# A change to a kernel

A Trainium2 kernel in Tile for eight cores. Each change is traced through the code before it is run; then its result is given, and at the end why.

## The inputs

From the reference program:

~~~python
D_MODEL = 1024
BATCH = 1
SEQ = 256
DEPTH = 2
CHUNK = 64
N_A_LAYERS = max(1, DEPTH // 2)
N_B_LAYERS = DEPTH - N_A_LAYERS
GLA_HEADS = 4
GLA_DK = D_MODEL // 2 // GLA_HEADS
GLA_DV = D_MODEL // GLA_HEADS
GLA_GATE_RANK = 16
GLA_GATE_TAU = 16.0
GLA_HK = GLA_HEADS * GLA_DK
GLA_HV = GLA_HEADS * GLA_DV
GLA_IN = 2 * GLA_HK + 2 * GLA_HV + GLA_GATE_RANK
DIFF_HEADS = 8
DIFF_DH = D_MODEL // (2 * DIFF_HEADS)
DIFF_DV = 2 * DIFF_DH
DIFF_QK = DIFF_HEADS * DIFF_DH
Q_BLOCK = 128
REL_BUCKETS = 32
REL_MAX_DIST = 128
MOE_GROUPS = 4
MOE_EXPERTS_PER_GROUP = 4
MOE_EXPERTS = MOE_GROUPS * MOE_EXPERTS_PER_GROUP
MOE_TOPK = 2
MOE_FF = D_MODEL // 2
DEEPNORM_ALPHA = (2.0 * DEPTH) ** 0.25
DEEPNORM_BETA = (8.0 * DEPTH) ** -0.25
LN_EPS = 1e-5
NEG_INF = -1e30
kernel_name = 'hybrid_gla_diffattn_hmoe_yoco'
_drawn_inputs = setup_float32
def setup_float32(seed: int = 0) -> dict:
    key = jax.random.key(0)
    ks = jax.random.split(key, 24)
    def nrm(k, shape, scale):
        return jax.random.normal(k, shape, jnp.float32) * scale
    D = D_MODEL
    return {
        'x': nrm(ks[0], (BATCH, SEQ, D), 1.0),
        'a_w_in': nrm(ks[1], (N_A_LAYERS, D, GLA_IN), D ** -0.5),
        'a_w_gate2': nrm(ks[2], (N_A_LAYERS, GLA_GATE_RANK, GLA_HK), GLA_GATE_RANK ** -0.5),
        'a_b_gate': nrm(ks[3], (N_A_LAYERS, GLA_HK), 0.1),
        'a_g_norm': 1.0 + nrm(ks[4], (N_A_LAYERS, GLA_HV), 0.02),
        'a_w_out': nrm(ks[5], (N_A_LAYERS, GLA_HV, D), GLA_HV ** -0.5 * DEEPNORM_BETA),
        'kv_w': nrm(ks[6], (D, 2 * DIFF_QK + DIFF_HEADS * DIFF_DV), D ** -0.5),
        'b_w_q': nrm(ks[7], (N_B_LAYERS, D, 2 * DIFF_QK), D ** -0.5),
        'b_lam_q1': nrm(ks[8], (N_B_LAYERS, DIFF_DH), 0.1),
        'b_lam_k1': nrm(ks[9], (N_B_LAYERS, DIFF_DH), 0.1),
        'b_lam_q2': nrm(ks[10], (N_B_LAYERS, DIFF_DH), 0.1),
        'b_lam_k2': nrm(ks[11], (N_B_LAYERS, DIFF_DH), 0.1),
        'b_g_sub': 1.0 + nrm(ks[12], (N_B_LAYERS, DIFF_DV), 0.02),
        'b_w_out': nrm(ks[13], (N_B_LAYERS, DIFF_HEADS * DIFF_DV, D), (DIFF_HEADS * DIFF_DV) ** -0.5 * DEEPNORM_BETA),
        'rel_table': nrm(ks[14], (REL_BUCKETS, DIFF_HEADS), 0.2),
        'moe_w_group': nrm(ks[15], (DEPTH, D, MOE_GROUPS), D ** -0.5),
        'moe_b_group': nrm(ks[16], (DEPTH, MOE_GROUPS), 0.01),
        'moe_w_router': nrm(ks[17], (DEPTH, D, MOE_EXPERTS), D ** -0.5),
        'moe_b_router': nrm(ks[18], (DEPTH, MOE_GROUPS, MOE_EXPERTS_PER_GROUP), 0.01),
        'moe_w_gate': nrm(ks[19], (DEPTH, MOE_EXPERTS, D, MOE_FF), D ** -0.5),
        'moe_w_up': nrm(ks[20], (DEPTH, MOE_EXPERTS, D, MOE_FF), D ** -0.5),
        'moe_w_down': nrm(ks[21], (DEPTH, MOE_EXPERTS, MOE_FF, D), MOE_FF ** -0.5 * DEEPNORM_BETA),
        'ln_g': 1.0 + nrm(ks[22], (DEPTH, 2, D), 0.02),
        'ln_b': nrm(ks[23], (DEPTH, 2, D), 0.02),
    }
def setup_float32(seed=0):
    import zlib
    import numpy as np
    out = dict(_drawn_inputs(seed))
    spreads = {}
    factors = {'a_b_gate': 4.601,
     'a_g_norm': 7.799,
     'b_lam_k1': 8.0,
     'b_lam_q2': 8.0,
     'b_g_sub': 8.0,
     'moe_b_group': 7.457,
     'moe_b_router': 7.872}
    for name, (base, spread) in spreads.items():
        noise = np.random.default_rng([zlib.crc32(name.encode()), seed]).standard_normal(out[name].shape)
        drawn = base * np.exp(spread * noise) if base else spread * noise
        out[name] = jnp.asarray(drawn.astype(out[name].dtype))
    for name, factor in factors.items():
        out[name] = (out[name] * factor).astype(out[name].dtype)
    return out
def setup_inputs():
    return {k: jnp.asarray(v).astype(jnp.bfloat16) for k, v in setup_float32(0).items()}
~~~

## The kernel

This version passes the check below. Parts that the changes do not touch are left out, as marked.

~~~python
import math
import numpy as np
import concourse.bass as bass
from concourse import mybir
BF = mybir.dt.bfloat16
F32 = mybir.dt.float32
I32 = mybir.dt.int32
ALU = mybir.AluOpType
ACT = mybir.ActivationFunctionType
AX = mybir.AxisListType
G = [list(range(8))]
R8 = ("core_a", "core_b", "hbm")
# ... lines 13 to 15 left out
LAMBDA_INIT = 0.8 - 0.6 * math.exp(-0.3)
# ... lines 17 to 29 left out
def rel_bucket_of(rel):
# ... lines 31 to 35 left out
    for i, edge in enumerate(BUCKET_EDGES):
        if n >= edge:
            large = 9 + i
    return base + min(large, 15)
BUCKET_EDGES = (12, 16, 23, 32, 46, 64, 91)
C_ID, C_TRI, C_PRE, C_IOTA, C_CH, C_PM, C_U, C_END = 0, 128, 256, 384, 672, 680, 808, 872
B_E, B_SJ, B_END = 0, 384, 512
def const_block():
    c = np.zeros((128, C_END), np.float32)
    p = np.arange(128)
    c[:, C_ID:C_ID + 128] = np.eye(128)
    c[:, C_TRI:C_TRI + 128] = (p[:, None] > p[None, :]) & (p[:, None] // 64 == p[None, :] // 64)
    c[:, C_PRE:C_PRE + 128] = p[:, None] <= p[None, :]
    slot = np.arange(288) + 1
    c[:, C_IOTA:C_IOTA + 288] = np.where(slot <= 256, slot, 512)[None, :]
    c[:, C_CH:C_CH + 2] = p[:, None] // 64 == np.arange(2)[None, :]
    c[p, C_PM + ((p // 16) % 4) * 32 + (p // 64) * 16 + p % 16] = 1.0
    for u in range(2):
        c[p, C_U + u * 32 + u * 16 + p % 16] = 1.0
    return c
def short_block():
    c = np.zeros((32, B_END), np.float32)
    for idx in range(383):
        c[rel_bucket_of(idx - 255), B_E + idx] = 1.0
    p = np.arange(128)
    c[(p // 16) % 4, B_SJ + p] = 1.0
    return c
def sel_block():
    p = np.arange(128)
    key = (p // 64) * 16 + p % 16
    return (key[:, None] == key[None, :]).astype(np.float32) / 1024.0
def kernel(tc, ins, outs):
    import ml_dtypes
    nc = tc.nc
    out = outs[0]
    pid_s = nc.sync.partition_id()
    pid_v = nc.vector.partition_id()
    pid_g = nc.gpsimd.partition_id()
    head = nc.sync.snap(pid_s // 2)
    cst_d = nc.inline_tensor(const_block().astype(ml_dtypes.bfloat16), name="cst_d")
    sht_d = nc.inline_tensor(short_block().astype(ml_dtypes.bfloat16), name="sht_d")
    sel_d = nc.inline_tensor(sel_block(), name="sel_d")
    sync_dep = mybir.DependencyInfo(mybir.DependencyClass.Sync, mybir.DependencyReason.DATA)
    from contextlib import ExitStack
    with ExitStack() as es:
        sb = es.enter_context(tc.sbuf_pool(name="sb", bufs=1))
        wk_ = es.enter_context(tc.sbuf_pool(name="wk", bufs=2))
        ps = es.enter_context(tc.psum_pool(name="ps", bufs=8))
        dr = es.enter_context(tc.tile_pool(name="dr", bufs=1, space=bass.MemoryType.DRAM))
        def bank(dt=F32, cols=512):
            return ps.tile([128, cols], dt, name="bank", tag="bank")
        def T(name, shape, dt=BF):
# ... lines 88 to 95 stand in the diff
            dma(out=x_sb[:, t, :], in_=ins["x"][0, t * 128:(t + 1) * 128, :])
        cst = T("cst", [128, C_END])
        nc.scalar.dma_start(out=cst[:], in_=cst_d[:, :])
        ident = cst[:, C_ID:C_ID + 128]
        w_in = ins["a_w_in"][0].rearrange("(k p) f -> p k f", p=128)
        wlr = T("wlr", [128, 8, 16])
        dma(out=wlr[:], in_=w_in[:, :, 3072:3088])
        wk = T("wk_w", [128, 8, 128])
        dma(out=wk[:], in_=w_in[:, :, bass.ds(head * 128 + 512, 128)])
        wv = T("wv_w", [128, 8, 256])
        dma(out=wv[:], in_=w_in[:, :, bass.ds(head * 256 + 1024, 256)])
        wr = T("wr_w", [128, 8, 128])
        dma(out=wr[:], in_=w_in[:, :, bass.ds(pid_s * 128 + 2048, 128)])
        wq = T("wq_w", [128, 8, 128])
        dma(out=wq[:], in_=w_in[:, :, bass.ds(head * 128, 128)])
        wo = [T(f"wo{l}", [128, 1024]) for l in range(2)]
        dma(out=wo[0][:], in_=ins["a_w_out"][0])
        gdma = nc.gpsimd.dma_start
# ... lines 114 to 133 stand in the diff
        for i, n in enumerate(("b_lam_q1", "b_lam_k1", "b_lam_q2", "b_lam_k2")):
# ... lines 135 to 143 stand in the diff
            dma(after, out=rw[:, l, :, 4:20], in_=ins["moe_w_router"][l].rearrange("(k c) e -> c k e", c=128))
        ewg = [[T(f"ewg{l}{e}", [128, 8, 512]) for e in range(2)] for l in range(2)]
        ewu = [[T(f"ewu{l}{e}", [128, 8, 512]) for e in range(2)] for l in range(2)]
        ewd = [[T(f"ewd{l}{e}", [128, 4, 1024]) for e in range(2)] for l in range(2)]
        def moe_pieces(l):
            out_ = []
            for e in range(2):
                for dst, n in ((ewg[l][e], "moe_w_gate"), (ewu[l][e], "moe_w_up")):
                    src = ins[n][l, e].rearrange("(k p) f -> p k f", p=128)
                    for h in range(2):
                        out_.append((dst[:, h * 4:(h + 1) * 4, :], src[:, h * 4:(h + 1) * 4, :]))
            for e in range(2):
                src = ins["moe_w_down"][l, e].rearrange("(k p) f -> p k f", p=128)
                for h in range(2):
                    out_.append((ewd[l][e][:, h * 2:(h + 1) * 2, :], src[:, h * 2:(h + 1) * 2, :]))
            return out_
        pieces = [moe_pieces(l) for l in range(2)]
        def load_pieces(l, n, after=None):
            for _ in range(n):
                dst, src = pieces[l].pop(0)
# ... lines 164 to 179 stand in the diff
        onesq2 = T("onesq2", [128, 128])
        nc.vector.memset(onesq2[:], 1.0 / 128.0)
        copy_rr = [0]
# ... lines 183 to 202 stand in the diff
            for k in range(8):
                nc.tensor.transpose(pt[:, k * 128:(k + 1) * 128], x_sb[:, t, k * 128:(k + 1) * 128], ident)
            for hf in range(2):
                evac(xT[:, hf * 4:hf * 4 + 4, t * 128:(t + 1) * 128],
                     pt[:, hf * 512:(hf + 1) * 512].rearrange("p (k t) -> p k t", k=4))
        lrT = T("lrT", [17, 256])
        nc.vector.memset(lrT[:], 1.0)
        p0 = bank()
        for k in range(8):
            mm(p0[0:16, 0:256], lhsT=wlr[:, k, :], rhs=xT[:, k, :], start=(k == 0), stop=(k == 7))
        nc.vector.tensor_copy(lrT[0:16, :], p0[0:16, 0:256])
# ... lines 214 to 250 stand in the diff
        rt = T("rt", [128, 256], F32)
# ... lines 252 to 257 stand in the diff
        Sb = T("Sb", [128, 4, 256])
        for c in range(4):
            t, lo = c // 2, (c % 2) * 64
            sp = bank()
            mm(sp[:, 0:256], lhsT=kd[lo:lo + 64, t * 128:(t + 1) * 128], rhs=vs[lo:lo + 64, t, :], start=True, stop=True)
            if c == 0:
                nc.vector.tensor_copy(S[:, c, :], sp[:, 0:256])
            else:
                nc.vector.scalar_tensor_tensor(S[:, c, :], S[:, c - 1, :], dec[:, c:c + 1], sp[:, 0:256], op0=ALU.mult, op1=ALU.add)
            nc.scalar.copy(Sb[:, c, :], S[:, c, :])
        op_ = bank()
        for c in range(4):
            for hf in range(2):
                mm(op_[:, hf * 256 + c * 64:hf * 256 + c * 64 + 64], lhsT=Sb[:, c, hf * 128:(hf + 1) * 128],
                   rhs=qT[:, c * 64:(c + 1) * 64], start=True, stop=True)
        osq = T("osq", [128, 512])
        nc.scalar.activation(osq[:], op_[:], ACT.Square)
        half = nc.vector.snap(pid_v % 2)
        og = T("og", [128, 256])
        nc.vector.scalar_tensor_tensor(og[:], op_[:, bass.ds(half * 256, 256)], gnh[:, 0:1], sr[:], op0=ALU.mult, op1=ALU.mult)
        rstd = T("rstd", [128, 2], F32)
        rsd = T("rsd", [128, 2], F32)
        def rms(nh, ones):
            b = bank()
            for t in range(2):
                for hf in range(nh):
                    mm(b[:, t:t + 1], lhsT=osq[:, hf * 256 + t * 128:hf * 256 + t * 128 + 128], rhs=ones[:, 0:1],
                       start=(hf == 0), stop=(hf == nh - 1))
            nc.scalar.activation(rsd[:], b[:, 0:2], ACT.Sqrt, bias=eps_t[:])
            nc.vector.reciprocal(rstd[:], rsd[:])
        rms(2, onesq)
        ybuf = T("ybuf", [128, 2, 1024])
        recv = T("recv", [128, 2, 1024])
        def outproj(og_t, w):
            for t in range(2):
                for hf in range(2):
                    b = bank()
# ... lines 295 to 313 stand in the diff
                    n += cc.remote_dma_broadcast_einops(
                        recv[:, t, :], ybuf[:, t, :], remote_sem=cc.sems[0],
                        rearrange="R (S i) f -> S (R i) f", sizes=dict(S=8, i=16))
                cc.wait_inc(cc.sems[0], n, acquire=[recv[:]])
            for u in range(2):
                for g in range(4):
                    c0 = (g % 2) * 512 + u * 256
                    mm(b[g * 32:(g + 1) * 32, 0:256], lhsT=cst[:, C_U + u * 32:C_U + u * 32 + 32],
                       rhs=recv[:, g // 2, c0:c0 + 256], start=False, stop=(u == 1), tile_position=(0, g * 32))
            return b
        hb = T("hb", [128, 256])
        h32 = T("h32", [128, 256], F32)
        zf = T("zf", [128, 256], F32)
        zu = T("zu", [128, 256], F32)
        zs = T("zs", [128, 256], F32)
        st2 = T("st2", [128, 2], F32)
        lnt = T("lnt", [128, 4], F32)
        def owner_ln(i, b):
            z = b[:, 0:256]
            nc.scalar.activation(zs[:], z, ACT.Square, accum_out=st2[:, 1:2])
# ... lines 334 to 347 stand in the diff
        def transpose_h():
# ... lines 349 to 358 stand in the diff
            for j in range(4):
                for hf in range(2):
                    k = j * 2 + hf
                    mm(b[0:32, 0:20], lhsT=hT[:, hf, j * 32:(j + 1) * 32],
                       rhs=rw[:, l, k, :], start=False, stop=(k == 7))
            gm = wk_.tile([32, 8], F32, name="gm")
            ngm, gs, rg, nm, es_, rs = (gm[:, k:k + 1] for k in range(6))
            nc.vector.tensor_reduce(ngm, b[0:32, 0:4], axis=AX.X, op=ALU.max, negate=True)
            ge = wk_.tile([32, 4], F32, name="ge")
            nc.scalar.activation(ge[:], b[0:32, 0:4], ACT.Exp, bias=ngm, accum_out=gs)
            pen = wk_.tile([32, 4], F32, name="pen")
            nc.vector.tensor_scalar(pen[:], b[0:32, 0:4], ngm, 1e30, op0=ALU.add, op1=ALU.mult)
            em = wk_.tile([32, 16], F32, name="em")
            nc.vector.tensor_tensor(em[:].rearrange("p (g e) -> p g e", g=4), b[0:32, 4:20].rearrange("p (g e) -> p g e", g=4),
                                    pen[:].unsqueeze(2).to_broadcast([32, 4, 4]), op=ALU.add)
            nc.vector.tensor_reduce(nm, em[:], axis=AX.X, op=ALU.max, negate=True)
            m8 = wk_.tile([32, 8], F32, name="m8")
            nc.vector.max(m8[:], em[:])
            nc.vector.reciprocal(rg, gs)
            ex = wk_.tile([32, 16], F32, name="ex")
            nc.scalar.activation(ex[:], em[:], ACT.Exp, bias=nm)
# ... lines 380 to 387 stand in the diff
                    n += cc.remote_dma_broadcast_einops(
                        hall[:, t, :], hb[t * 64:(t + 1) * 64, :], remote_sem=cc.sems[0],
# ... lines 390 to 395 stand in the diff
                    rearrange="R (t i) (S e) -> S (R i) t e", sizes=dict(S=8, t=2, i=16, e=2))
                cc.wait_inc(cc.sems[0], n, acquire=[hall[:]])
                cc.wait_inc(cc.sems[1], m, acquire=[w2[:]])
        iota = cst[:, C_IOTA:C_IOTA + 288]
        posm = T("posm", [128, 4], F32)
        w2h = T("w2h", [128, 4], F32)
        P_ = T("P_", [128, 2, 2 * 96])
        Pw = T("Pw", [128, 2, 2 * 96])
        PwT = T("PwT", [128, 2, 256])
        xe = xT
        hd = T("hd", [128, 2, 4, 96])
        tg = T("tg", [128, 2, 384], F32)
        tu = T("tu", [128, 2, 384], F32)
# ... lines 409 to 414 stand in the diff
            it = iota[:, r * C:(r + 1) * C]
            Pv = P_[:, :, 0:2 * C]
            Pwv = Pw[:, :, 0:2 * C]
            for t in range(2):
                nc.vector.tensor_tensor(Pv[:, t, :].rearrange("p (e s) -> p e s", e=2), it.unsqueeze(1).to_broadcast([128, 2, C]),
                                        posm[:, 2 * t:2 * t + 2].unsqueeze(2).to_broadcast([128, 2, C]), op=ALU.is_equal)
                nc.gpsimd.tensor_tensor(Pwv[:, t, :].rearrange("p (e s) -> p e s", e=2), Pv[:, t, :].rearrange("p (e s) -> p e s", e=2),
                                        w2h[:, 2 * t:2 * t + 2].unsqueeze(2).to_broadcast([128, 2, C]), op=ALU.mult)
            kb = 512 // (2 * C)
            for q in range(8 // kb):
                b = bank()
                for kk in range(kb):
                    k = q * kb + kk
                    for t in range(2):
                        mm(b[:, kk * 2 * C:(kk + 1) * 2 * C], lhsT=hall[:, t, k * 128:(k + 1) * 128],
                           rhs=Pv[:, t, :], start=(t == 0), stop=(t == 1))
                evac(xe[:, q * kb:(q + 1) * kb, 0:2 * C], b[:, 0:kb * 2 * C].rearrange("p (k s) -> p k s", k=kb))
            for e in range(2):
                gb = []
                for w in (ewg[l][e], ewu[l][e]):
                    b = bank()
                    for m in range(4):
                        for k in range(8):
                            mm(b[:, m * C:(m + 1) * C], lhsT=w[:, k, m * 128:(m + 1) * 128], rhs=xe[:, k, e * C:(e + 1) * C],
                               start=(k == 0), stop=(k == 7))
                    gb.append(b[:, 0:4 * C])
                tgv, tuv = tg[:, e, 0:4 * C], tu[:, e, 0:4 * C]
                nc.scalar.activation(tgv, gb[0], ACT.Tanh, scale=0.5)
                nc.vector.scalar_tensor_tensor(tuv, tgv, 1.0, gb[0], op0=ALU.add, op1=ALU.mult)
                nc.vector.tensor_tensor(hd[:, e, :, 0:C], tuv.rearrange("p (m s) -> p m s", m=4),
                                        gb[1].rearrange("p (m s) -> p m s", m=4), op=ALU.mult)
                if e == 0:
                    b = bank(BF, 1024)
                    if two:
                        for t in range(2):
                            nc.tensor.transpose(b[:, t * 128:(t + 1) * 128], Pwv[:, t, :], ident)
                        nc.scalar.copy(PwT[:, 0, :], b[:, 0:256])
                    else:
                        for ee in range(2):
                            for t in range(2):
                                nc.tensor.transpose(b[0:C, ee * 256 + t * 128:ee * 256 + (t + 1) * 128], Pwv[:, t, ee * C:(ee + 1) * C], ident)
                        nc.scalar.copy(PwT[0:C, :, :].rearrange("p e t -> p (e t)"), b[0:C, 0:512])
            if two:
                for hf in range(2):
                    b = bank()
                    for m in range(4):
                        for e in range(2):
                            mm(b[e * 64:(e + 1) * 64, :], lhsT=hd[:, e, m, 0:C], rhs=ewd[l][e][:, m, hf * 512:(hf + 1) * 512],
                               start=(m == 0), stop=(m == 3))
                    evac(ye[:, 0, hf * 512:(hf + 1) * 512], b[:])
            else:
                for e in range(2):
                    for hf in range(2):
                        b = bank()
                        for m in range(4):
                            mm(b[0:C, :], lhsT=hd[:, e, m, 0:C], rhs=ewd[l][e][:, m, hf * 512:(hf + 1) * 512],
                               start=(m == 0), stop=(m == 3))
                        evac(ye[0:C, e, hf * 512:(hf + 1) * 512], b[0:C, :])
            for t in range(2):
                for hf in range(2):
                    b = bank()
                    cols = slice(hf * 512, (hf + 1) * 512)
                    if two:
                        mm(b[:], lhsT=PwT[:, 0, t * 128:(t + 1) * 128], rhs=ye[:, 0, cols], start=True, stop=True)
                    else:
                        for e in range(2):
# ... lines 481 to 487 stand in the diff
            C = CAPS[l]
            w2f = w2[:].rearrange("p t e -> p (t e)")
            mask = wk_.tile([128, 4], BF, name="mask")
            nc.vector.tensor_scalar(mask[:], w2f, 0.0, None, op0=ALU.is_gt)
            nc.vector.tensor_scalar(w2h[:], w2f, 0.5, None, op0=ALU.mult)
# ... lines 493 to 506 stand in the diff
                with tc.If(n > r * C):
                    moe_round(l, r)
# ... lines 509 to 556 stand in the diff
            n = cc.remote_dma_broadcast_einops(hTa[:], hT[:].rearrange("p h t -> p (h t)"), remote_sem=cc.sems[0], repeat="R p f -> S p R f")
            cc.wait_inc(cc.sems[0], n, acquire=[hTa[:]])
        hv = hTa[:].rearrange("p r (h j t i) -> p h j t r i", h=2, t=2, j=4)
        def hblk(k):
            return hv[:, k % 2, k // 2]
        qkb = []
        for which in range(2):
            b = bank()
            for k in range(8):
                mm(b[:, 0:256], lhsT=wqk[:, k, 2 * which:2 * which + 2, :], rhs=hblk(k), start=(k == 0), stop=(k == 7))
            qkb.append(b)
# ... lines 568 to 575 stand in the diff
            mm(b[:, 0:256], lhsT=wav[:, k, :], rhs=hblk(k), start=(k == 0), stop=(k == 7))
        vT = T("vT", [128, 256])
        nc.scalar.copy(vT[:], b[:, 0:256])
        b = bank(BF, 1024)
        for t in range(2):
# ... lines 581 to 625 stand in the diff
            ns = [cc.remote_dma_broadcast_einops(
                hall[:, t, :], hb[t * 64:(t + 1) * 64, :], remote_sem=cc.sems[t],
                repeat="R (j i) f -> S (R i) (j f)", sizes=dict(j=4, i=16, f=256)) for t in range(2)]
            for t in range(2):
                cc.wait_inc(cc.sems[t], ns[t], acquire=[hall[:, t, :]])
        for t in range(2):
            nc.sync.dma_start(out=ov[t], in_=hall[:, t, :])
~~~

## The check

Each version is built for the chip and then run in the instruction-level simulator with its race detector on. The run must end, and the outputs must be finite and agree with the reference within bounds. A version can fail by a data race, a semaphore race, a deadlock, NaN or inf, wrong values, a read of memory that it has not written, or a refusal by the build. The simulator fills memory that was never written with NaN and refuses most reads of bytes that still belong to an earlier tile. Tile gives a tile its slot at its first write; tiles of one tag take their slots in the order in which the code first writes them, while other ready work may be reordered; a deadlock over slots is found when the kernel is built.

## Change 1, to the kernel above

~~~diff
--- before.py
+++ after.py
@@ -88,8 +88,8 @@
             return sb.tile(shape, dt, name=name)
         def dma(after=None, **kw):
             d = nc.sync.dma_start(**kw)
-            if after is not None:
-                tc.add_manual_dep(d.ins, after.ins.name, sync_dep)
+            for g in after or ():
+                tc.add_manual_dep(d.ins, g.ins.name, sync_dep)
             return d
         x_sb = T("x_sb", [128, 2, 1024])
         for t in range(2):
@@ -114,20 +114,23 @@
         wg2 = T("wg2", [17, 128])
         gdma(out=wg2[0:16, :], in_=ins["a_w_gate2"][0])
         gdma(out=wg2[16:17, :], in_=ins["a_b_gate"][:, :])
+        lnp = T("lnp", [4, 2, 4, 256])
+        for i, n in enumerate(("ln_g", "ln_b")):
+            gdma(out=lnp[:, i, :, :], in_=ins[n][:, :, :].rearrange("l s (j f) -> j (l s) f", j=4))
+        sht = T("sht", [32, B_END])
+        gdma(out=sht[:], in_=sht_d[:, :])
         gn = T("gn", [128, 1])
         gdma(out=gn[:], in_=ins["a_g_norm"][:, :].rearrange("o p -> p o"))
+        sel = T("sel", [128, 128], F32)
+        gdma(out=sel[:], in_=sel_d[:, :])
         xo = T("xo", [128, 256])
         for t in range(2):
             for j in range(4):
                 gdma(out=xo[t * 64 + j * 16:t * 64 + j * 16 + 16, :],
                      in_=ins["x"][0, bass.ds(pid_g * 16 + t * 128, 16), j * 256:(j + 1) * 256])
-        sht = T("sht", [32, B_END])
-        gdma(out=sht[:], in_=sht_d[:, :])
-        sel = T("sel", [128, 128], F32)
-        gdma(out=sel[:], in_=sel_d[:, :])
-        lnp = T("lnp", [4, 2, 4, 256])
-        for i, n in enumerate(("ln_g", "ln_b")):
-            gdma(out=lnp[:, i, :, :], in_=ins[n][:, :, :].rearrange("l s (j f) -> j (l s) f", j=4))
+        rb = T("rb", [1, 2, 20])
+        gdma(out=rb[:, :, 0:4], in_=ins["moe_b_group"][:, :].unsqueeze(0))
+        gdma(out=rb[:, :, 4:20], in_=ins["moe_b_router"][:, :, :].rearrange("l g e -> l (g e)").unsqueeze(0))
         tcol = T("tcol", [32, 1])
         gdma(out=tcol[:], in_=ins["rel_table"][:, :])
         lamv = T("lamv", [128, 4, 64])
@@ -135,9 +138,6 @@
             gdma(out=lamv[:, i, :], in_=ins[n][:, :].to_broadcast([128, 64]))
         gsub = T("gsub", [128, 1])
         gdma(out=gsub[:], in_=ins["b_g_sub"][:, :].rearrange("o p -> p o"))
-        rb = T("rb", [1, 2, 20])
-        gdma(out=rb[:, :, 0:4], in_=ins["moe_b_group"][:, :].unsqueeze(0))
-        gdma(out=rb[:, :, 4:20], in_=ins["moe_b_router"][:, :, :].rearrange("l g e -> l (g e)").unsqueeze(0))
         rw = T("rw", [128, 2, 8, 20])
         def load_rw(l, after=None):
             dma(after, out=rw[:, l, :, 0:4], in_=ins["moe_w_group"][l].rearrange("(k c) e -> c k e", c=128))
@@ -164,16 +164,17 @@
                 dma(after, out=dst, in_=src)
         wqk = T("wqk", [128, 8, 4, 64])
         wav = T("wav", [128, 8, 128])
-        def load_attn(after=None):
-            kvw = ins["kv_w"][:, :].rearrange("(k p) f -> p k f", p=128)
-            qw = ins["b_w_q"][0].rearrange("(k p) f -> p k f", p=128)
+        kvw = ins["kv_w"][:, :].rearrange("(k p) f -> p k f", p=128)
+        qw = ins["b_w_q"][0].rearrange("(k p) f -> p k f", p=128)
+        def load_attn_qk(after=None):
             for i, (src, base) in enumerate(((qw, 0), (qw, 512), (kvw, 0), (kvw, 512))):
                 dma(after, out=wqk[:, :, i, :], in_=src[:, :, bass.ds(pid_s * 64 + base, 64)])
+        def load_attn_v(after=None):
             dma(after, out=wav[:], in_=kvw[:, :, bass.ds(pid_s * 128 + 1024, 128)])
             dma(after, out=wo[1][:], in_=ins["b_w_out"][0])
         load_rw(0)
-        load_pieces(0, 4)
-        ones_bf = T("ones_bf", [128, 128])
+        load_pieces(0, 3)
+        ones_bf = T("ones_bf", [128, 512])
         nc.vector.memset(ones_bf[:], 1.0)
         onesq = T("onesq", [128, 128])
         nc.vector.memset(onesq[:], 1.0 / 256.0)
@@ -183,20 +184,26 @@
         def evac(dst, src):
             copy_rr[0] ^= 1
             if copy_rr[0]:
-                nc.vector.tensor_copy(dst, src)
-            else:
-                nc.scalar.copy(dst, src)
+                return nc.vector.tensor_copy(dst, src)
+            return nc.scalar.copy(dst, src)
         mm = nc.tensor.matmul
         eps_t = T("eps_t", [128, 1], F32)
         nc.vector.memset(eps_t[:], EPS)
         scr = T("scr", [128, 1], F32)
         pinned = tc.keep_in_program_order
-        def table(f):
-            pinned(nc.scalar.activation(scr[:], eps_t[:], f))
+        order_dep = mybir.DependencyInfo(mybir.DependencyClass.NoSync, mybir.DependencyReason.DATA)
+        def table(f, behind=None):
+            a = nc.scalar.activation(scr[:], eps_t[:], f)
+            if behind is None:
+                pinned(a)
+            else:
+                tc.add_manual_dep(a.ins, behind.ins.name, order_dep)
         def warm(n):
             b = bank()
             for _ in range(n):
-                pinned(mm(b[:], lhsT=ident, rhs=cst[:, 0:512], start=True, stop=True))
+                pinned(mm(b[:], lhsT=ones_bf[:, 0:128], rhs=ones_bf[:], start=True, stop=True))
+        table(ACT.Softplus)
+        warm(7)
         xT = T("xT", [128, 8, 256])
         for t in range(2):
             pt = bank(BF, 1024)
@@ -214,37 +221,35 @@
         zp = bank()
         for t in range(2):
             mm(zp[:, t * 128:(t + 1) * 128], lhsT=lrT[:, t * 128:(t + 1) * 128], rhs=wg2[:], start=True, stop=True)
-        za = T("za", [128, 256], F32)
-        nc.scalar.activation(za[:], zp[:, 0:256], ACT.Abs)
-        nc.scalar.activation(za[:], za[:], ACT.Exp, scale=-1.0)
-        zl = T("zl", [128, 256], F32)
-        nc.scalar.activation(zl[:], za[:], ACT.Ln, bias=1.0)
         la = T("la", [128, 256])
-        nc.vector.scalar_tensor_tensor(la[:], zp[:, 0:256], 0.0, zl[:], op0=ALU.min, op1=ALU.subtract)
+        sp_ = nc.scalar.activation(la[:], zp[:, 0:256], ACT.Softplus, scale=-1.0)
+        table(ACT.Exp, sp_)
+        kd = T("kd", [128, 256])
+        kp = bank()
+        for t in range(2):
+            for k in range(8):
+                mm(kp[:, t * 128:(t + 1) * 128], lhsT=xT[:, k, t * 128:(t + 1) * 128], rhs=wk[:, k, :], start=(k == 0), stop=(k == 7))
+        vs = T("vs", [128, 2, 256])
+        vp = bank()
+        for t in range(2):
+            for k in range(8):
+                mm(vp[:, t * 256:(t + 1) * 256], lhsT=xT[:, k, t * 128:(t + 1) * 128], rhs=wv[:, k, :], start=(k == 0), stop=(k == 7))
+        nc.scalar.copy(vs[:].rearrange("p t v -> p (t v)"), vp[:])
         cp = bank()
         for t in range(2):
             mm(cp[:, t * 128:(t + 1) * 128], lhsT=cst[:, C_TRI:C_TRI + 128], rhs=la[:, t * 128:(t + 1) * 128], start=True, stop=True)
             mm(cp[:, 256 + 2 * t:258 + 2 * t], lhsT=la[:, t * 128:(t + 1) * 128], rhs=cst[:, C_CH:C_CH + 2], start=True, stop=True)
         ek = T("ek", [128, 260], F32)
-        nc.scalar.activation(ek[:], cp[:, 0:260], ACT.Exp, scale=1.0 / 16.0)
+        nc.scalar.activation(ek[:], cp[:, 0:260], ACT.Exp, scale=-1.0 / 16.0)
         dec = ek[:, 256:260]
-        kd = T("kd", [128, 256])
-        kp = bank()
-        for t in range(2):
-            for k in range(8):
-                mm(kp[:, t * 128:(t + 1) * 128], lhsT=xT[:, k, t * 128:(t + 1) * 128], rhs=wk[:, k, :], start=(k == 0), stop=(k == 7))
         nc.vector.tensor_tensor(kd[:], kp[:, 0:256], ek[:, 0:256], op=ALU.mult)
-        vs = T("vs", [128, 2, 256])
-        vp = bank()
-        for t in range(2):
-            for k in range(8):
-                mm(vp[:, t * 256:(t + 1) * 256], lhsT=xT[:, k, t * 128:(t + 1) * 128], rhs=wv[:, k, :], start=(k == 0), stop=(k == 7))
-        nc.scalar.copy(vs[:].rearrange("p t v -> p (t v)"), vp[:])
-        qT = T("qT", [128, 256])
-        qp = bank()
-        for k in range(8):
-            mm(qp[:, 0:256], lhsT=wq[:, k, :], rhs=xT[:, k, :], start=(k == 0), stop=(k == 7))
-        nc.scalar.mul(qT[:], qp[:, 0:256], 128.0 ** -0.5)
+        lng = T("lng", [128, 4, 256])
+        lnb = T("lnb", [128, 4, 256])
+        for i, dst in enumerate((lng, lnb)):
+            for hf in range(2):
+                b = bank()
+                pinned(mm(b[:], lhsT=sht[0:4, B_SJ:B_SJ + 128], rhs=lnp[:, i, hf * 2:hf * 2 + 2, :], start=True, stop=True))
+                pinned(evac(dst[:, hf * 2:hf * 2 + 2, :].rearrange("p a f -> p (a f)"), b[:]))
         rp = bank()
         for k in range(8):
             mm(rp[:, 0:256], lhsT=wr[:, k, :], rhs=xT[:, k, :], start=(k == 0), stop=(k == 7))
@@ -252,6 +257,11 @@
         nc.scalar.activation(rt[:], rp[:, 0:256], ACT.Tanh, scale=0.5)
         sr = T("sr", [128, 256], F32)
         nc.vector.scalar_tensor_tensor(sr[:], rt[:], 1.0, rp[:, 0:256], op0=ALU.add, op1=ALU.mult)
+        qT = T("qT", [128, 256])
+        qp = bank()
+        for k in range(8):
+            mm(qp[:, 0:256], lhsT=wq[:, k, :], rhs=xT[:, k, :], start=(k == 0), stop=(k == 7))
+        nc.scalar.mul(qT[:], qp[:, 0:256], 128.0 ** -0.5)
         gnh = T("gnh", [128, 1], F32)
         nc.scalar.mul(gnh[:], gn[:], 0.5)
         S = T("S", [128, 4, 256], F32)
@@ -295,19 +305,19 @@
                     mm(b[:], lhsT=og_t[:, t * 128:(t + 1) * 128], rhs=w[:, hf * 512:(hf + 1) * 512], start=True, stop=True)
                     dst = ybuf[:, t, hf * 512:(hf + 1) * 512]
                     if hf == 0:
-                        nc.vector.tensor_scalar(dst, b[:], rstd[:, t:t + 1], None, op0=ALU.mult)
+                        v_ = nc.vector.tensor_scalar(dst, b[:], rstd[:, t:t + 1], None, op0=ALU.mult)
                     else:
-                        last = nc.scalar.activation(dst, b[:], ACT.Copy, scale=rstd[:, t:t + 1])
-            return last
+                        a_ = nc.scalar.activation(dst, b[:], ACT.Copy, scale=rstd[:, t:t + 1])
+            return v_, a_
         alphaI = T("alphaI", [128, 128], F32)
         nc.vector.tensor_scalar(alphaI[:], ident, ALPHA, None, op0=ALU.mult)
         xo32 = T("xo32", [128, 256], F32)
         nc.gpsimd.tensor_copy(xo32[:], xo[:])
-        def to_owner(res, nwarm=6):
+        def residual(res):
             b = bank()
             mm(b[:, 0:256], lhsT=alphaI[:], rhs=res, start=True, stop=False)
-            table(ACT.Sqrt)
-            warm(nwarm)
+            return b
+        def to_owner(b):
             with tc.collective(replica_groups=G, shared_outs=[recv[:]], sems=1) as cc:
                 n = 0
                 for t in range(2):
@@ -334,14 +344,16 @@
             nc.vector.tensor_scalar(zf[:], z, 1.0, 0.0, op0=ALU.mult, op1=ALU.add, accum_out=st2[:, 0:1])
             s = bank()
             mm(s[:, 0:2], lhsT=sel[:], rhs=st2[:], start=True, stop=True)
-            mean, var, sd, rs = (lnt[:, k:k + 1] for k in range(4))
+            var, sd, rs = (lnt[:, k:k + 1] for k in range(3))
+            mean = lnt[:, 3:4]
             nc.vector.tensor_copy(mean, s[:, 0:1])
-            nc.vector.scalar_tensor_tensor(var, mean, mean, s[:, 1:2], op0=ALU.mult, op1=ALU.subtract, reverse1=True)
-            nc.scalar.activation(sd, var, ACT.Sqrt, bias=eps_t[:])
-            table(ACT.Exp)
+            nc.vector.scalar_tensor_tensor(var, s[:, 0:1], mean, s[:, 1:2], op0=ALU.mult, op1=ALU.subtract, reverse1=True)
+            sq = nc.scalar.activation(sd, var, ACT.Sqrt, bias=eps_t[:])
+            if i < 3:
+                table(ACT.Exp, sq)
             nc.vector.scalar_tensor_tensor(zu[:], zf[:], mean, lng[:, i, :], op0=ALU.subtract, op1=ALU.mult)
             nc.vector.reciprocal(rs, sd)
-            nc.vector.scalar_tensor_tensor(hb[:], zu[:], rs, lnb[:, i, :], op0=ALU.mult, op1=ALU.add)
+            gates["hb"] = nc.vector.scalar_tensor_tensor(hb[:], zu[:], rs, lnb[:, i, :], op0=ALU.mult, op1=ALU.add)
             if i < 3:
                 nc.vector.scalar_tensor_tensor(h32[:], zu[:], rs, lnb[:, i, :], op0=ALU.mult, op1=ALU.add)
         hT = T("hT", [128, 2, 128])
@@ -349,10 +361,12 @@
             b = bank(BF, 1024)
             for hf in range(2):
                 nc.tensor.transpose(b[:, hf * 128:(hf + 1) * 128], hb[:, hf * 128:(hf + 1) * 128], cst[:, C_PM:C_PM + 128])
-            nc.vector.tensor_copy(hT[:].rearrange("p h t -> p (h t)"), b[:, 0:256])
+            gates["hT"] = nc.vector.tensor_copy(hT[:].rearrange("p h t -> p (h t)"), b[:, 0:256])
         hall = T("hall", [128, 2, 1024])
         w2 = T("w2", [128, 2, 2], F32)
         cmb = T("cmb", [32, 16], F32)
+        router_out = [None]
+        gates = {}
         def router(l):
             b = bank()
             mm(b[0:32, 0:20], lhsT=ones_bf[0:1, 0:32], rhs=rb[:, l, :], start=True, stop=False)
@@ -380,8 +394,8 @@
             ex2 = wk_.tile([32, 16], F32, name="ex2")
             nc.vector.scalar_tensor_tensor(ex2[:], em[:], m8[:, 1:2], ex[:], op0=ALU.is_ge, op1=ALU.mult, accum_out=es_)
             nc.vector.reciprocal(rs, es_)
-            nc.vector.tensor_scalar(cmb[:], ex2[:], rs, rg, op0=ALU.mult, op1=ALU.mult)
-        def gather_h(l):
+            router_out[0] = nc.vector.tensor_scalar(cmb[:], ex2[:], rs, rg, op0=ALU.mult, op1=ALU.mult)
+        def gather_h(l, on_cmb=None):
             with tc.collective(replica_groups=G, shared_outs=[hall[:], w2[:]], sems=2) as cc:
                 n = 0
                 for t in range(2):
@@ -390,6 +404,7 @@
                         repeat="R (j i) f -> S (R i) (j f)", sizes=dict(j=4, i=16, f=256))
                 transpose_h()
                 router(l)
+                gates["cmb"] = router_out[0]
                 warm(8)
                 m = cc.remote_dma_broadcast_einops(
                     w2[:], cmb[:], remote_sem=cc.sems[1],
@@ -409,6 +424,7 @@
         ye = T("ye", [128, 2, 1024])
         cnt_f = T("cnt_f", [128, 4], F32)
         cnt_i = T("cnt_i", [1, 1], I32)
+        tail = {}
         def moe_round(l, r):
             C = CAPS[l]
             two = C <= 64
@@ -481,7 +497,7 @@
                             mm(b[:], lhsT=PwT[0:C, e, t * 128:(t + 1) * 128], rhs=ye[0:C, e, cols], start=(e == 0), stop=(e == 1))
                     dst = ybuf[:, t, cols]
                     if r == 0:
-                        evac(dst, b[:])
+                        tail[hf] = evac(dst, b[:])
                     else:
                         nc.vector.tensor_tensor(dst, dst, b[:], op=ALU.add)
         def moe(l, loads):
@@ -493,14 +509,16 @@
             b = bank()
             mm(b[:, 0:2], lhsT=cst[:, C_PRE:C_PRE + 128], rhs=mask[:, 0:2], start=True, stop=True)
             mm(b[:, 2:4], lhsT=cst[:, C_PRE:C_PRE + 128], rhs=mask[:, 2:4], start=True, stop=False)
-            mm(b[:, 2:4], lhsT=ones_bf[:], rhs=mask[:, 0:2], start=False, stop=True)
-            mm(b[:, 4:6], lhsT=ones_bf[:], rhs=mask[:, 0:2], start=True, stop=False)
-            mm(b[:, 4:6], lhsT=ones_bf[:], rhs=mask[:, 2:4], start=False, stop=True)
+            mm(b[:, 2:4], lhsT=ones_bf[:, 0:128], rhs=mask[:, 0:2], start=False, stop=True)
+            mm(b[:, 4:6], lhsT=ones_bf[:, 0:128], rhs=mask[:, 0:2], start=True, stop=False)
+            mm(b[:, 4:6], lhsT=ones_bf[:, 0:128], rhs=mask[:, 2:4], start=False, stop=True)
             pos = nc.vector.tensor_tensor(posm[:], b[:, 0:4], mask[:], op=ALU.mult)
-            loads(pos)
             nc.vector.tensor_reduce(cnt_f[0:1, 0:1], b[0:1, 4:6], axis=AX.X, op=ALU.max)
             nc.vector.tensor_copy(cnt_i[:], cnt_f[0:1, 0:1])
             moe_round(l, 0)
+            z = residual(h32[:])
+            table(ACT.Sqrt, tail[1])
+            loads(tuple(tail.values()))
             n = nc.values_load(cnt_i[0:1, 0:1], engines=(mybir.EngineType.PE, mybir.EngineType.DVE, mybir.EngineType.Activation, mybir.EngineType.Pool),
                                min_val=0, max_val=256)
             def more(r):
@@ -509,48 +527,58 @@
                     if (r + 1) * C < 256:
                         more(r + 1)
             more(1)
-        g0 = outproj(og, wo[0])
-        load_pieces(0, 3, g0)
-        lng = T("lng", [128, 4, 256])
-        lnb = T("lnb", [128, 4, 256])
-        for i, dst in enumerate((lng, lnb)):
-            for hf in range(2):
-                b = bank()
-                mm(b[:], lhsT=sht[0:4, B_SJ:B_SJ + 128], rhs=lnp[:, i, hf * 2:hf * 2 + 2, :], start=True, stop=True)
-                evac(dst[:, hf * 2:hf * 2 + 2, :].rearrange("p a f -> p (a f)"), b[:])
+            return z
+        z = residual(xo32[:])
+        gs_ = outproj(og, wo[0])
+        load_pieces(0, 3, gs_)
+        Bt = T("Bt", [128, 256])
+        nc.gpsimd.memset(Bt[0:64, 192:256], -1e30)
         tb = T("tb", [32, 128])
-        nc.vector.tensor_copy(tb[:], tcol[:, 0:1].to_broadcast([32, 128]))
+        pinned(nc.vector.tensor_copy(tb[:], tcol[:, 0:1].to_broadcast([32, 128])))
         b = bank()
-        mm(b[:, 0:384], lhsT=tb[:], rhs=sht[0:32, B_E:B_E + 384], start=True, stop=True)
+        pinned(mm(b[:, 0:384], lhsT=tb[:], rhs=sht[0:32, B_E:B_E + 384], start=True, stop=True))
         trow = T("trow", [128, 384])
-        nc.scalar.copy(trow[:], b[:, 0:384])
+        pinned(nc.vector.tensor_copy(trow[:], b[:, 0:384]))
         td = dr.tile([128 * 384], BF, name="td")
         gdma(out=td[:].rearrange("(p f) -> p f", p=128), in_=trow[:])
-        Bt = T("Bt", [128, 256])
-        gdma(out=Bt[:], in_=td[127:127 + 128 * 383].rearrange("(p f) -> p f", p=128)[:, 0:256])
-        nc.vector.memset(Bt[0:64, 192:256], -1e30)
+        skew = td[127:127 + 128 * 383].rearrange("(p f) -> p f", p=128)
+        gdma(out=Bt[0:64, 0:192], in_=skew[0:64, 0:192])
+        gdma(out=Bt[64:128, :], in_=skew[64:128, 0:256])
         lt = T("lt", [128, 4], F32)
-        lj = T("lj", [128, 64], F32)
-        for i in range(2):
-            nc.vector.tensor_tensor(lj[:], lamv[:, 2 * i, :], lamv[:, 2 * i + 1, :], op=ALU.mult)
-            nc.vector.tensor_reduce(lt[:, i:i + 1], lj[:], axis=AX.X, op=ALU.add)
-        nc.scalar.activation(lt[:, 0:2], lt[:, 0:2], ACT.Exp)
+        lj = T("lj", [128, 2, 64], F32)
+        lv = lamv[:].rearrange("p (i two) d -> p i two d", two=2)
+        pinned(nc.vector.tensor_tensor(lj[:], lv[:, :, 0, :], lv[:, :, 1, :], op=ALU.mult))
+        pinned(nc.vector.tensor_reduce(lt[:, 0:2], lj[:], axis=AX.X, op=ALU.add))
+        gs2 = T("gs2", [128, 1], F32)
+        pinned(nc.vector.tensor_scalar(gs2[:], gsub[:], 1.0 - LAMBDA_INIT, None, op0=ALU.mult))
         lam = lt[:, 2:3]
-        nc.vector.tensor_tensor(lt[:, 3:4], lt[:, 0:1], lt[:, 1:2], op=ALU.subtract)
-        nc.vector.tensor_scalar(lam, lt[:, 3:4], LAMBDA_INIT, -1.0, op0=ALU.add, op1=ALU.mult)
-        gs2 = T("gs2", [128, 1], F32)
-        nc.scalar.mul(gs2[:], gsub[:], 1.0 - LAMBDA_INIT)
-        z = to_owner(xo32[:])
+        def finish_lambda():
+            nc.scalar.activation(lt[:, 0:2], lt[:, 0:2], ACT.Exp)
+            nc.vector.tensor_tensor(lt[:, 3:4], lt[:, 0:1], lt[:, 1:2], op=ALU.subtract)
+            nc.vector.tensor_scalar(lam, lt[:, 3:4], LAMBDA_INIT, -1.0, op0=ALU.add, op1=ALU.mult)
+        to_owner(z)
         owner_ln(0, z)
+        load_pieces(0, 2, (gates["hb"],))
         gather_h(0)
-        def loads0(ins_):
-            load_pieces(0, 5, ins_)
-            load_attn(ins_)
-            load_rw(1, ins_)
-        moe(0, loads0)
-        z = to_owner(h32[:])
+        finish_lambda()
+        load_pieces(0, 4, (gates["cmb"],))
+        load_attn_qk()
+        def loads0(g):
+            load_attn_v(g)
+            load_rw(1)
+            load_pieces(1, 2)
+        z = moe(0, loads0)
+        to_owner(z)
         owner_ln(1, z)
         transpose_h()
+        load_pieces(1, 10, (gates["hT"],))
+        sb_ = []
+        for t in range(2):
+            K = 128 * (t + 1)
+            b = bank()
+            for sc in range(2):
+                pinned(mm(b[:, sc * K:(sc + 1) * K], lhsT=ident, rhs=Bt[:, 256 - K:256], start=True, stop=False))
+            sb_.append(b)
         warm(6)
         hTa = T("hTa", [128, 8, 256])
         with tc.collective(replica_groups=G, shared_outs=[hTa[:]], sems=1) as cc:
@@ -568,8 +596,7 @@
         qa = T("qa", [128, 256])
         ka = T("ka", [128, 256])
         nc.scalar.mul(qa[:], qkb[0][:, 0:256], 0.125)
-        kai = nc.vector.tensor_copy(ka[:], qkb[1][:, 0:256])
-        load_pieces(1, 12, kai)
+        nc.vector.tensor_copy(ka[:], qkb[1][:, 0:256])
         va = T("va", [128, 2, 128])
         b = bank()
         for k in range(8):
@@ -581,45 +608,42 @@
             nc.tensor.transpose(b[:, t * 128:(t + 1) * 128], vT[:, t * 128:(t + 1) * 128], ident)
         nc.vector.tensor_copy(va[:].rearrange("p t v -> p (t v)"), b[:, 0:256])
         wT = T("wT", [128, 3, 128])
-        for t in range(2):
+        ob = bank()
+        for t in (1, 0):
             K = 128 * (t + 1)
-            off = 256 - K
-            pr = []
-            for s in range(2):
-                b = bank()
-                mm(b[:, 0:K], lhsT=qa[s * 64:(s + 1) * 64, t * 128:(t + 1) * 128], rhs=ka[s * 64:(s + 1) * 64, 0:K], start=True, stop=True)
-                sc = wk_.tile([128, 256], F32, name=f"sc{s}")
-                nc.vector.tensor_tensor(sc[:, 0:K], b[:, 0:K], Bt[:, off:256], op=ALU.add)
-                mx = wk_.tile([128, 4], F32, name=f"mx{s}")
-                nc.vector.tensor_reduce(mx[:, 0:1], sc[:, 0:K], axis=AX.X, op=ALU.max)
-                nc.vector.tensor_scalar(mx[:, 1:2], mx[:, 0:1], -1.0, None, op0=ALU.mult)
-                p = wk_.tile([128, 256], F32, name=f"pr{s}")
-                nc.scalar.activation(p[:, 0:K], sc[:, 0:K], ACT.Exp, bias=mx[:, 1:2], accum_out=mx[:, 2:3])
-                nc.vector.reciprocal(mx[:, 3:4], mx[:, 2:3])
-                pr.append((p, mx))
-            (p1, x1), (p2, x2) = pr
-            c2 = wk_.tile([128, 1], F32, name="c2")
-            nc.vector.tensor_tensor(c2[:], x2[:, 3:4], lam, op=ALU.mult)
-            nc.vector.tensor_scalar(p1[:, 0:K], p1[:, 0:K], x1[:, 3:4], None, op0=ALU.mult)
-            wb = wk_.tile([128, 256], BF, name="wb")
-            nc.vector.scalar_tensor_tensor(wb[:, 0:K], p2[:, 0:K], c2[:], p1[:, 0:K], op0=ALU.mult, op1=ALU.add)
-            b = bank(BF, 1024)
+            b = sb_[t]
+            for sc in range(2):
+                mm(b[:, sc * K:(sc + 1) * K], lhsT=qa[sc * 64:(sc + 1) * 64, t * 128:(t + 1) * 128],
+                   rhs=ka[sc * 64:(sc + 1) * 64, 0:K], start=False, stop=True)
+            st = wk_.tile([128, 6], F32, name="st")
+            nc.vector.tensor_reduce(st[:, 0:2], b[:, 0:2 * K].rearrange("p (s k) -> p s k", s=2), axis=AX.X, op=ALU.max, negate=True)
+            pb = wk_.tile([128, 512], BF, name="pb")
+            for sc in range(2):
+                last_exp = nc.scalar.activation(pb[:, sc * K:(sc + 1) * K], b[:, sc * K:(sc + 1) * K], ACT.Exp,
+                                                bias=st[:, sc:sc + 1], accum_out=st[:, 2 + sc:3 + sc])
+            nc.vector.reciprocal(st[:, 4:6], st[:, 2:4])
+            dg = wk_.tile([128, 2, 128], BF, name="dg")
+            nc.vector.tensor_scalar(dg[:, 0, :], ident, st[:, 4:5], None, op0=ALU.mult)
+            nc.vector.tensor_scalar(dg[:, 1, :], ident, st[:, 5:6], lam, op0=ALU.mult, op1=ALU.mult)
+            b = bank()
             for kk in range(t + 1):
-                nc.tensor.transpose(b[:, kk * 128:(kk + 1) * 128], wb[:, kk * 128:(kk + 1) * 128], ident)
-            evac(wT[:, t:t + t + 1, :].rearrange("p a b -> p (a b)"), b[:, 0:K])
-        ob = bank()
-        mm(ob[:, 0:128], lhsT=va[:, 0, :], rhs=wT[:, 0, :], start=True, stop=True)
-        for kk in range(2):
-            mm(ob[:, 128:256], lhsT=va[:, kk, :], rhs=wT[:, 1 + kk, :], start=(kk == 0), stop=(kk == 1))
+                for sc in range(2):
+                    mm(b[:, kk * 128:(kk + 1) * 128], lhsT=pb[:, sc * K + kk * 128:sc * K + (kk + 1) * 128], rhs=dg[:, sc, :],
+                       start=(sc == 0), stop=(sc == 1))
+            nc.vector.tensor_copy(wT[:, t:t + t + 1, :].rearrange("p a b -> p (a b)"), b[:, 0:K])
+            for kk in range(t + 1):
+                mm(ob[:, t * 128:(t + 1) * 128], lhsT=va[:, kk, :], rhs=wT[:, t + kk, :], start=(kk == 0), stop=(kk == t))
+        table(ACT.Sqrt, last_exp)
         nc.scalar.activation(osq[:, 0:256], ob[:, 0:256], ACT.Square)
         rms(1, onesq2)
         nc.vector.tensor_scalar(og[:], ob[:, 0:256], gs2[:, 0:1], None, op0=ALU.mult)
-        g1 = outproj(og, wo[1])
-        z = to_owner(h32[:])
+        z = residual(h32[:])
+        gs_ = outproj(og, wo[1])
+        to_owner(z)
         owner_ln(2, z)
         gather_h(1)
-        moe(1, lambda ins_: None)
-        z = to_owner(h32[:])
+        z = moe(1, lambda g: None)
+        to_owner(z)
         owner_ln(3, z)
         ov = out[0].rearrange("(t p) d -> t p d", p=128)
         with tc.collective(replica_groups=G, shared_outs=[hall[:]], sems=2) as cc:
~~~

### Trace

1. The hunks in the diff's order.
   - `dma`: `after` becomes a tuple.
   - gpsimd loads: `lnp`, `sht`, `sel`, `rb` move.
   - `load_attn` splits in two. `load_pieces(0, 4)` becomes 3. `ones_bf` becomes [128, 512].
   - `evac` returns its instruction. `table` gains `behind`. `warm` reads `ones_bf`. `table(ACT.Softplus)` and `warm(7)` are added.
   - Gate: Softplus replaces Abs/Exp/Ln. `kp`, `vp`, `qp` move. `lng`/`lnb` are built earlier with pinning.
   - `outproj` returns two instructions. `to_owner` splits into `residual` and `to_owner(b)`.
   - `owner_ln`: column assignment in `lnt`, operands of the variance, `gates`.
   - `gather_h`, `transpose_h`, `router`, `moe`: gates, `tail`, a residual bank returned from `moe`.
   - Bias table `Bt`: gpsimd memset plus two DMAs. Lambda work is batched and finished later.
   - Attention: two score banks `sb_` are preloaded with the bias; softmax reads PSUM; `dg` folds normalisation and transpose into matmuls.

2. Loads. Does the piece count close? `moe_pieces` gives 2·2·2 + 2·2 = 12. Layer 0 pops 3 + 3 + 2 + 4 = 12, layer 1 pops 2 + 10 = 12. Every `after` passed is a tuple: `gs_`, `(gates["hb"],)`, `(gates["cmb"],)`, `tuple(tail.values())`, `(gates["hT"],)`. `gates` is created after `owner_ln` is defined but before it is called. Attention weights: `load_attn_qk()` and, through `loads0`, `load_attn_v(g)` both precede the attention reads. Closed by the counts.

3. Warm-up. `warm(7)` reads `ones_bf[:, 0:128]` and `ones_bf[:]`, and `nc.vector.memset(ones_bf[:], 1.0)` comes earlier in the code. The output [128, 512] fp32 is one bank. The count matmuls now take `ones_bf[:, 0:128]`, so M stays 128. `ones_bf[0:1, 0:32]` in the router remains inside the tile. Closed.

4. Gate algebra. The old `la` was min(z,0) − ln(1+exp(−|z|)), which is log sigmoid z. The new one is softplus(−z), its negative. `ek` changes from `scale=1.0 / 16.0` to `scale=-1.0 / 16.0`, so the signs cancel, and `dec` is a view of `ek` and follows. The printed pages list no `Softplus` by name and neither include nor exclude it; this point is not settled there.

5. Residual banks. Can `z` starve the pool of eight? Before the first collective it is the only long holder; `outproj` and the `tb` product take banks that are evacuated. In `moe` it is first written after `moe_round(l, 0)`, and later conditional rounds run with seven others. `moe_round` holds few at once: two `gb` banks, plus the transpose bank. In attention two `sb_` banks are held while `qkb` holds two and `wav`/transpose banks pass through, well under eight. No cycle appears.
   Residual accumulation: one `start=True` over all 128 partitions of `b[:, 0:256]`, then `start=False` writes in four quadrants. No other start falls in that bank between, so the sums add. `h32` is read by `residual(h32[:])` before the next `owner_ln` rewrites it, a tracked dependency.

6. `table(ACT.Sqrt, tail[1])` adds a NoSync edge. `tail[1]` is on ScalarE by the parity of `copy_rr`. The activation only writes `scr` from `eps_t`, so the edge carries no data and no wait is lost.

7. `owner_ln`. The new line is `nc.vector.scalar_tensor_tensor(var, s[:, 0:1], mean, s[:, 1:2], ...)`. The tensor inputs are `s[:, 0:1]` and `s[:, 1:2]`, both in PSUM bank `s`; `mean` is a pointer scalar. Before, the first input was `mean` in SBUF. The Trainium skill's PSUM page allows a VectorE instruction one PSUM tensor input; with two, the second reads as zeros and no error is reported. On silicon the variance would become −mean², and Sqrt would get a negative input wherever mean² exceeds EPS. This is a breach of a hardware rule. Whether the builder refuses it or the simulator imitates it is not shown: the rule is described as silent. It stays an open fault.

8. `Bt`. `skew` needs 127 + 128·383 = 49151 elements of 49152. The three writers cover disjoint parts: memset [0:64, 192:256], DMA [0:64, 0:192], DMA [64:128, 0:256]. Every byte is written, and the mask no longer needs to follow a DMA. Bias row i uses columns 256 − K to 256: for t=0 columns 128–255, for t=1 all. The identity matmul multiplies finite −1e30 by 0 or 1. Closed.

9. Lambda. `lj` [128, 2, 64] reduces along X to two values in `lt[:, 0:2]`; `finish_lambda()` runs in the code before attention reads `lam`. The result is −(difference + LAMBDA_INIT), as before. Closed.

10. Score banks. The preload is
   `for sc in range(2): pinned(mm(b[:, sc * K:(sc + 1) * K], lhsT=ident, rhs=Bt[:, 256 - K:256], start=True, stop=False))`.
   For t=1, K=256: sc=0 writes columns 0–255, sc=1 columns 256–511, together 2048 bytes, one bank. For t=0, K=128: columns 0–127 and 128–255 of another bank.
   Do two open groups in one bank survive two starts? The PSUM page of the Trainium skill says a `first_mm` matmul clears the bits of the whole 2 KiB bank in the quadrants it writes, though not the data. Traced for t=1:
   - sc=0 start: bits of 0–255 set, data = bias.
   - sc=1 start: all bits of the bank cleared, then 256–511 set. Bits of 0–255 are now clear, data still bias.
   - later `start=False` on 0–255 with `qa`/`ka` rows 0–63: bits clear, so it overwrites. Bias and mask are lost.
   - `start=False` on 256–511: bits set, so it adds. Bias kept.
   The same happens for t=0. The pins keep program order; the reverse order would lose the other half. No intervening write resets the bits.

11. Consequence. Map 0 of every head has raw scores, without the relative bias and without −1e30 at rows 0–63 and the last 64 keys. The first 64 queries of each block thus see the next 64 keys in map 0. The values are finite: the maximum, Exp and sum all use these raw scores consistently. `b_g_sub` is scaled by 8, so the attention term is large beside the residual, and the second MoE's routing may flip too. A difference above the bounds is expected.

12. Rest of attention. `dg[:, 1, :]` uses two fp32 pointer scalars, `st[:, 5:6]` and `lam`. In the product `pb` × `dg`, groups sc=0, 1 are consecutive per kk, so a later start does not break a finished one. `ob` likewise finishes t=1 before the t=0 start; the data stay. `pb` width 2K ≤ 512. These close, and the contrast shows that only the `sb_` groups are open at the same time.

13. Weighing. The lost bias in step 10 is certain on every schedule and by the written-bits gives finite, wrong scores. The two PSUM operands of step 7 are met earlier, and would lead to a refusal or NaN if that rule is enforced; nothing printed shows that it is. The forecast is wrong values, with a refusal as the next most likely ending.

Verdict before the run: it gives wrong values (chance of passing: 4 in 100).

### Result

The version deadlocked.

~~~text
concourse.bass_interp.DeadlockException: Deadlock detected!
Tile bank_753 (needed by I-748, BassTileConditionalBlock from kernel.py::525) is waiting for a slot of tag 'bank' (without tag= or offset=, a tile's tag is its name) of pool 'ps' (bufs=8); only 1 of that tag's slots is held (by bank_726), but this control-flow block can't start until as many are free as its body uses.
If the tiles on a line above must be live at the same time, raise bufs= for their tag or give some of them another tag.
~~~

## Trying a fix

The message says that the conditional block of line 525, which needs bank_753, cannot start until enough of the eight `bank` slots are free for its body; bank_726 holds one. In `moe`, the added `z = residual(h32[:])` writes a bank before `with tc.If(n > r * C)`. Its reader, `owner_ln`, comes only after the matmuls of `to_owner` on `recv`, which follow the sends of `ybuf` that the block writes, so the slot cannot be freed before the block; bank_726 is likely that tile. The body reuses one tag often enough to want all eight. The residual must first be written after `more(1)`; a smaller pool demand would need a rewrite of `moe_round`. Two further faults are mended: step 10's second start clears the first score group's bits, and step 7's variance takes two PSUM inputs.

~~~diff
--- before.py
+++ after.py
@@ -348,5 +348,5 @@
             mean = lnt[:, 3:4]
             nc.vector.tensor_copy(mean, s[:, 0:1])
-            nc.vector.scalar_tensor_tensor(var, s[:, 0:1], mean, s[:, 1:2], op0=ALU.mult, op1=ALU.subtract, reverse1=True)
+            nc.vector.scalar_tensor_tensor(var, mean, mean, s[:, 1:2], op0=ALU.mult, op1=ALU.subtract, reverse1=True)
             sq = nc.scalar.activation(sd, var, ACT.Sqrt, bias=eps_t[:])
             if i < 3:
@@ -517,5 +517,4 @@
             nc.vector.tensor_copy(cnt_i[:], cnt_f[0:1, 0:1])
             moe_round(l, 0)
-            z = residual(h32[:])
             table(ACT.Sqrt, tail[1])
             loads(tuple(tail.values()))
@@ -528,5 +527,5 @@
                         more(r + 1)
             more(1)
-            return z
+            return residual(h32[:])
         z = residual(xo32[:])
         gs_ = outproj(og, wo[0])
@@ -578,5 +577,5 @@
             b = bank()
             for sc in range(2):
-                pinned(mm(b[:, sc * K:(sc + 1) * K], lhsT=ident, rhs=Bt[:, 256 - K:256], start=True, stop=False))
+                pinned(mm(b[:, sc * K:(sc + 1) * K], lhsT=ident, rhs=Bt[:, 256 - K:256], start=(sc == 0), stop=False))
             sb_.append(b)
         warm(6)
~~~

No bank is then live across the conditional block, as in the version before the change. By the written bits, in each score bank the first preload clears all bits, the second overwrites its own columns and sets them, and both later products add. The variance has one PSUM input. Left open are how the simulator treats a first write without a start, whether `Softplus` is carried out, and the new manual edges. A pass is likelier than not. Chance of passing: 77 in 100.

The patched version failed with a data race.

~~~text
concourse.bass_interp.WorkerRaceCondition: Worker process crashed during simulation: 1 (exit code 1), 2 (exit code 1), 3 (exit code 1), 4 (exit code 1), 5 (exit code 1), 6 (exit code 1), 7 (exit code 1), 8 (exit code 1)
Worker 1 raised bass_rust.PsumBankConflict: PSUM bank conflict (core 0): PE WRITE(bank_1387) and the earlier PE WRITE(bank_1387) both use PSUM bank 7, partitions 0-31, and nothing orders them: the earlier instruction is PE instruction #710 and engine PE is only synchronized with PE instructions through #692. PSUM collision: two Tensor Engine matmuls from different row tiles (stationary operands at SBUF partitions 0 and 64, tiling mode 64x128) write the same PSUM bank quadrant (partitions 0-127 and 0-127) without ordering. The PE array runs different row tiles of one tiling mode concurrently; o [cut]
[cut]
~~~

### A second try, on top of the first

The slot deadlock is gone and a fault that it hid now shows: two matmuls write bank_1387 in PSUM bank 7 unordered, from row tiles at SBUF partitions 0 and 64, mode 64x128; the message is cut after that. Those are the score products: `qa[sc * 64:(sc + 1) * 64, ...]` puts head map 0 on rows 0-63 and map 1 on rows 64-127, and the change writes both into the single bank `sb_[t]`. Queue order does not keep different row tiles apart in one bank; the earlier instruction is #710, and PE is synchronized only through #692. Before the change each map had its own bank. The repair gives each map its own preloaded bank, which keeps the bias preload. A semaphore between the two products would also do, but the form of a PE wait on itself is not printed.

~~~diff
--- before.py
+++ after.py
@@ -575,8 +575,8 @@
         for t in range(2):
             K = 128 * (t + 1)
-            b = bank()
+            bs = [bank(), bank()]
             for sc in range(2):
-                pinned(mm(b[:, sc * K:(sc + 1) * K], lhsT=ident, rhs=Bt[:, 256 - K:256], start=(sc == 0), stop=False))
-            sb_.append(b)
+                pinned(mm(bs[sc][:, 0:K], lhsT=ident, rhs=Bt[:, 256 - K:256], start=True, stop=False))
+            sb_.append(bs)
         warm(6)
         hTa = T("hTa", [128, 8, 256])
@@ -611,13 +611,14 @@
         for t in (1, 0):
             K = 128 * (t + 1)
-            b = sb_[t]
+            bs = sb_[t]
             for sc in range(2):
-                mm(b[:, sc * K:(sc + 1) * K], lhsT=qa[sc * 64:(sc + 1) * 64, t * 128:(t + 1) * 128],
+                mm(bs[sc][:, 0:K], lhsT=qa[sc * 64:(sc + 1) * 64, t * 128:(t + 1) * 128],
                    rhs=ka[sc * 64:(sc + 1) * 64, 0:K], start=False, stop=True)
             st = wk_.tile([128, 6], F32, name="st")
-            nc.vector.tensor_reduce(st[:, 0:2], b[:, 0:2 * K].rearrange("p (s k) -> p s k", s=2), axis=AX.X, op=ALU.max, negate=True)
+            for sc in range(2):
+                nc.vector.tensor_reduce(st[:, sc:sc + 1], bs[sc][:, 0:K], axis=AX.X, op=ALU.max, negate=True)
             pb = wk_.tile([128, 512], BF, name="pb")
             for sc in range(2):
-                last_exp = nc.scalar.activation(pb[:, sc * K:(sc + 1) * K], b[:, sc * K:(sc + 1) * K], ACT.Exp,
+                last_exp = nc.scalar.activation(pb[:, sc * K:(sc + 1) * K], bs[sc][:, 0:K], ACT.Exp,
                                                 bias=st[:, sc:sc + 1], accum_out=st[:, 2 + sc:3 + sc])
             nc.vector.reciprocal(st[:, 4:6], st[:, 2:4])
~~~

Row tiles 0 and 64 now write different banks, and each bank holds one accumulation group with one start, so the bias stays. Four score banks, two of `qkb`, one for `wav` and one for the transpose make eight; `qkb` and the `wav` bank are freed without needing a later slot, so no cycle arises. Values after the attention, and any race the stopped run had not reached, remain open, yet a pass is likely. Chance of passing: 80 in 100.

The patched version passed the check.

The pass confirms that neither the slot wait nor the row-tile conflict remains and that the values are within bounds; the patched version was not run on a chip. The patch cures both faults. It gives up the residual product's place ahead of the conditional block, the joint reduction over both maps and two free banks. The variance and bias mends were not tested alone. "must first be written after `more(1)`" is too strong: a slot outside the tag would also do, but PSUM has eight banks and `bank` has all eight, so the tag would have to give one up.

## Why change 1 failed

Tile reserves the slots of `with tc.If(n > r * C):` as a whole, by the rule that the message states. One round calls `bank()` 13 times with C = 64 and 17 times with C = 96, against `bufs=8`, and seven free slots were not enough. With z moved behind the block the same body builds, since its calls share the eight slots. The wait is circular: the block waits for z's slot, while z's remaining matmuls in `to_owner` read `recv`, whose count includes this core's own sends of `ybuf`, which the block writes. The kernel before the change called `to_owner(h32[:])` only after `moe` returned, so no bank was held across the `If`.

The second fault has its own rule, on the Trainium skill's PSUM page: different row tiles may not write one PSUM bank at the same time, and software has to order them. Tile leaves two TensorE accesses to one bank in queue order, so nothing separates them. Before the change each map took its own `bank()`.

On a chip. The build stops while the instructions are being ordered, so no program exists and nothing reaches a chip.

The trace in hindsight. Step 5 asked the right question, and went wrong at "later conditional rounds run with seven others" and "No cycle appears". It assumed that tiles inside an `If` take slots one by one, as straight-line code does, and it counted only the banks live at once. The order of `z` and `more(1)`, with the number of `bank()` calls in a round, was there to be read.

Step 10 named the operand rows 0–63 of `qa` and `ka` but followed only the written-bits. It did not ask whether products from rows 0–63 and 64–127 may write one bank at once, and the first try kept that layout too.

Step 13 ranked wrong values first, although a build stop precedes any value.

Step 10's lost bias follows from the rule that it cites, but no run showed it: the first try altered the starts, and the patched version gives each map a bank with one start. Step 7's two PSUM operands were also mended before any run reached them. Step 4's doubt about `Softplus` is settled for the check, since the patched version keeps it and passed.

To carry over. When a change makes a PSUM tile live across a Tile `If`, compare the slots of its tag that remain free with the slots that the block's body uses (at most `bufs`, however many tiles it makes), since the block reserves them before it starts. A tile held from before the block to after it, and not used in the block, needs a slot outside that reservation. When a change merges two matmul outputs into one bank, also compare the start partitions of their operands: different row tiles of one tiling mode that write the same PSUM bank quadrant need different banks or an order between them.
